# A change to a kernel

A Trainium2 kernel in raw Bass for eight cores. Each change is traced through the code before it is run; then its result is given, and at the end why.

## The reference

~~~python
import jax, jax.numpy as jnp
from jax import lax
import numpy as np
D_MODEL = 1024
BATCH = 4
SEQ = 4096
DEPTH = 1
N_Q_HEADS = 16
N_KV_HEADS = 4
HEAD_DIM = 64
Q_WIDTH = N_Q_HEADS * HEAD_DIM
KV_WIDTH = N_KV_HEADS * HEAD_DIM
WINDOW = 128
BLOCK = 128
GMLP_WIDTH = 1024
GMLP_GROUPS = 8
GMLP_GROUP_DIM = GMLP_WIDTH // GMLP_GROUPS
CHUNK = 128
D_FF = 4 * D_MODEL
LN_EPS = 1e-5
DEEPNORM_ALPHA = (2 * DEPTH) ** 0.25
DEEPNORM_BETA = (8 * DEPTH) ** -0.25
IN_SPLITS = (Q_WIDTH, KV_WIDTH, KV_WIDTH, 2 * GMLP_WIDTH, D_MODEL, D_MODEL)
IN_WIDTH = sum(IN_SPLITS)
kernel_name = "hybrid_swa_gmlp_gated_deepnorm"
def layer_norm(x, g, b):
    xf = x.astype(jnp.float32)
    mu = jnp.mean(xf, axis=-1, keepdims=True)
    var = jnp.mean(jnp.square(xf - mu), axis=-1, keepdims=True)
    y = (xf - mu) * lax.rsqrt(var + LN_EPS)
    return (y * g.astype(jnp.float32) + b.astype(jnp.float32)).astype(x.dtype)
def sliding_window_attention(q, k, v, sinks):
    B, S = q.shape[0], q.shape[1]
    nb = S // BLOCK
    grp = N_Q_HEADS // N_KV_HEADS
    qb = q.reshape(B, nb, BLOCK, N_KV_HEADS, grp, HEAD_DIM)
    kb = k.reshape(B, nb, BLOCK, N_KV_HEADS, HEAD_DIM)
    vb = v.reshape(B, nb, BLOCK, N_KV_HEADS, HEAD_DIM)
    pad = ((0, 0), (1, 0), (0, 0), (0, 0), (0, 0))
    k_band = jnp.concatenate([jnp.pad(kb, pad)[:, :-1], kb], axis=2)
    v_band = jnp.concatenate([jnp.pad(vb, pad)[:, :-1], vb], axis=2)
    scale = HEAD_DIM ** -0.5
    scores = jnp.einsum('bnqhgd,bnshd->bnhgqs', qb, k_band).astype(jnp.float32) * scale
    q_pos = jnp.arange(BLOCK)[:, None] + BLOCK
    k_pos = jnp.arange(2 * BLOCK)[None, :]
    diff = q_pos - k_pos
    band = (diff >= 0) & (diff < WINDOW)
    blk = jnp.arange(nb)[:, None, None]
    valid = (blk > 0) | (k_pos[None] >= BLOCK)
    mask = band[None] & valid
    scores = jnp.where(mask[None, :, None, None], scores, -jnp.inf)
    sink = sinks.astype(jnp.float32).reshape(N_KV_HEADS, grp)[None, None, :, :, None, None]
    m = jnp.maximum(jnp.max(scores, axis=-1, keepdims=True), sink)
    p = jnp.exp(scores - m)
    denom = jnp.sum(p, axis=-1, keepdims=True) + jnp.exp(sink - m)
    probs = (p / denom).astype(v.dtype)
    out = jnp.einsum('bnhgqs,bnshd->bnqhgd', probs, v_band)
    return out.reshape(B, S, Q_WIDTH)
def chunked_spatial_gating(z, ln_g, ln_b, w_s, b_s):
    B, S = z.shape[0], z.shape[1]
    nc = S // CHUNK
    u, v = jnp.split(z, 2, axis=-1)
    v = layer_norm(v, ln_g, ln_b)
    vc = v.reshape(B, nc, CHUNK, GMLP_GROUPS, GMLP_GROUP_DIM)
    causal = jnp.tril(jnp.ones((CHUNK, CHUNK), dtype=bool))
    w = jnp.where(causal[None], w_s, jnp.zeros((), w_s.dtype))
    mixed = jnp.einsum('gts,bnsgd->bntgd', w, vc) + b_s.T[None, None, :, :, None]
    return u * mixed.reshape(B, S, GMLP_WIDTH)
def token_mixer(x, w_in, b_in, sinks, g_ln_g, g_ln_b, g_w_s, g_b_s, w_br_a, w_br_g, w_out):
    B, S = x.shape[0], x.shape[1]
    h = jnp.einsum('bsd,de->bse', x, w_in) + b_in
    offs = np.cumsum(IN_SPLITS)[:-1].tolist()
    q, k, v, z, gate_a, gate_g = jnp.split(h, offs, axis=-1)
    q = q.reshape(B, S, N_Q_HEADS, HEAD_DIM)
    k = k.reshape(B, S, N_KV_HEADS, HEAD_DIM)
    v = v.reshape(B, S, N_KV_HEADS, HEAD_DIM)
    y_a = sliding_window_attention(q, k, v, sinks) @ w_br_a
    y_g = chunked_spatial_gating(jax.nn.gelu(z), g_ln_g, g_ln_b, g_w_s, g_b_s) @ w_br_g
    mix = jax.nn.sigmoid(gate_a) * y_a + jax.nn.sigmoid(gate_g) * y_g
    return mix @ w_out
def squared_relu_mlp(x, w_up, w_down):
    return jnp.square(jax.nn.relu(x @ w_up)) @ w_down
def setup_inputs(seed: int = 0) -> dict:
    key = jax.random.key(seed)
    ks = jax.random.split(key, 18)
    f32 = jnp.float32
    L = DEPTH
    def nrm(k, shape, s):
        return jax.random.normal(k, shape, f32) * s
    return {
        "x": jax.random.normal(ks[0], (BATCH, SEQ, D_MODEL), f32),
        "w_in": nrm(ks[1], (L, D_MODEL, IN_WIDTH), D_MODEL ** -0.5),
        "b_in": nrm(ks[2], (L, IN_WIDTH), 0.02),
        "attn_sinks": nrm(ks[3], (L, N_Q_HEADS), 0.5),
        "gmlp_ln_g": 1.0 + nrm(ks[4], (L, GMLP_WIDTH), 0.05),
        "gmlp_ln_b": nrm(ks[5], (L, GMLP_WIDTH), 0.02),
        "gmlp_w_s": nrm(ks[6], (L, GMLP_GROUPS, CHUNK, CHUNK), CHUNK ** -0.5),
        "gmlp_b_s": 1.0 + nrm(ks[7], (L, GMLP_GROUPS, CHUNK), 0.1),
        "w_branch_attn": nrm(ks[8], (L, Q_WIDTH, D_MODEL), Q_WIDTH ** -0.5),
        "w_branch_gmlp": nrm(ks[9], (L, GMLP_WIDTH, D_MODEL), GMLP_WIDTH ** -0.5),
        "w_out": nrm(ks[10], (L, D_MODEL, D_MODEL), DEEPNORM_BETA * D_MODEL ** -0.5),
        "ln1_g": 1.0 + nrm(ks[11], (L, D_MODEL), 0.05),
        "ln1_b": nrm(ks[12], (L, D_MODEL), 0.02),
        "w_up": nrm(ks[13], (L, D_MODEL, D_FF), D_MODEL ** -0.5),
        "w_down": nrm(ks[14], (L, D_FF, D_MODEL), DEEPNORM_BETA * D_FF ** -0.5),
        "ln2_g": 1.0 + nrm(ks[15], (L, D_MODEL), 0.05),
        "ln2_b": nrm(ks[16], (L, D_MODEL), 0.02),
    }
def reference(x, w_in, b_in, attn_sinks, gmlp_ln_g, gmlp_ln_b, gmlp_w_s, gmlp_b_s,
              w_branch_attn, w_branch_gmlp, w_out, ln1_g, ln1_b, w_up, w_down, ln2_g, ln2_b):
    for l in range(DEPTH):
        mixed = token_mixer(x, w_in[l], b_in[l], attn_sinks[l], gmlp_ln_g[l], gmlp_ln_b[l],
                            gmlp_w_s[l], gmlp_b_s[l], w_branch_attn[l], w_branch_gmlp[l], w_out[l])
        x = layer_norm(DEEPNORM_ALPHA * x + mixed, ln1_g[l], ln1_b[l])
        x = layer_norm(DEEPNORM_ALPHA * x + squared_relu_mlp(x, w_up[l], w_down[l]), ln2_g[l], ln2_b[l])
    return x
~~~

## The kernel

This version passes the check below. Parts that the changes do not touch are left out, as marked.

~~~python
import contextlib
import numpy as np
import concourse.bass as bass
import concourse.mybir as mybir
from concourse.bass_utils import run_bass_kernel_spmd
F32 = mybir.dt.float32
BF16 = mybir.dt.bfloat16
AF = mybir.ActivationFunctionType
ALU = mybir.AluOpType
AX = mybir.AxisListType
D = 1024
SEQ = 4096
BATCH = 4
NCORES = 8
TOK = 2048
NB = 8
G = NB * 128
NG = TOK // G
NSLOT = 6
ALPHA = 2.0 ** 0.25
EPS = 1e-5
IN_W = 5632
DFF = 4096
NEG = -1.0e30
class Buf:
    __slots__ = ("name", "last_w", "readers")
    def __init__(self, name):
        self.name = name
        self.last_w = None
        self.readers = []
class Op:
    __slots__ = ("eng", "fn", "deps", "dma", "chan", "ndma", "signal", "ev_sem", "ev_val", "cost", "table")
    def __init__(self, eng, fn, dma, chan, ndma):
        self.eng = eng
        self.fn = fn
        self.deps = set()
        self.dma = dma
        self.chan = chan
        self.ndma = ndma
        self.signal = False
        self.ev_sem = None
        self.ev_val = None
        self.cost = 0.2
        self.table = None
ENGS = ("pe", "act", "dve", "pool", "sp")
class Prog:
    def __init__(self, nc, same_engine_sync=True):
        self.nc = nc
        self.ops = {e: [] for e in ENGS}
        self.same_engine_sync = same_engine_sync
    def op(self, eng, fn, reads=(), writes=(), dma=False, chan=None, ndma=1):
        o = Op(eng, fn, dma, chan, ndma)
        for b in reads:
            if b.last_w is not None:
                o.deps.add(b.last_w)
        for b in writes:
            if b.last_w is not None:
                o.deps.add(b.last_w)
            for r in b.readers:
                o.deps.add(r)
        for b in reads:
            b.readers.append(o)
        for b in writes:
            b.last_w = o
            b.readers = []
        o.deps.discard(o)
        if dma:
            if chan is None:
                chan = (list(writes) + list(reads))[0]
            o.chan = chan
        self.ops[eng].append(o)
        return o
    @staticmethod
    def alias_after(new_bufs, old_bufs):
        acc = []
        for b in old_bufs:
            if b.last_w is not None:
                acc.append(b.last_w)
            acc += b.readers
        for nb in new_bufs:
            nb.readers = nb.readers + acc
# ... lines 82 to 129 left out
    def build(self, final_waits=()):
        nc = self.nc
        self.schedule()
        for e in ENGS:
            for o in self.ops[e]:
                keep = set()
                for d in o.deps:
                    if d.dma:
                        keep.add(d)
                    elif d.eng == o.eng and not o.dma:
                        if o.eng == "pe":
                            continue
                        if self.same_engine_sync:
# ... lines 143 to 146 left out
                for d in keep:
                    d.signal = True
        for o in final_waits:
            o.signal = True
        chans = []
        seen = set()
        for e in ENGS:
            for o in self.ops[e]:
                if o.dma and id(o.chan) not in seen:
                    seen.add(id(o.chan))
                    chans.append(o.chan)
        with contextlib.ExitStack() as st:
            esem = {e: st.enter_context(nc.semaphore("s_" + e)) for e in ENGS if e != "sp"}
            csem = {id(c): st.enter_context(nc.semaphore("c_%d" % i)) for i, c in enumerate(chans)}
            ccount = {id(c): 0 for c in chans}
            for e in ENGS:
                cnt = 0
                for o in self.ops[e]:
                    if o.dma:
                        ccount[id(o.chan)] += 16 * o.ndma
                        o.ev_sem = csem[id(o.chan)]
                        o.ev_val = ccount[id(o.chan)]
                    elif o.signal:
                        cnt += 1
# ... lines 171 to 174 left out
            def run(eng_name, eng, tail=()):
                known = {}
                for o in prog.ops[eng_name]:
# ... lines 178 to 187 left out
                    r = o.fn(eng)
                    if o.dma:
                        rs = r if isinstance(r, (list, tuple)) else [r]
                        assert len(rs) == o.ndma
# ... lines 192 to 198 left out
            def _(eng):
                run("pe", eng)
            @block.scalar
            def _(eng):
                run("act", eng)
            @block.vector
            def _(eng):
                run("dve", eng)
            @block.gpsimd
            def _(eng):
                run("pool", eng)
            @block.sync
            def _(eng):
                run("sp", eng, tail=final_waits)
def build_program():
    nc = bass.Bass("TRN2", target_bir_lowering=False)
    def din(name, shape):
        return nc.dram_tensor(name, list(shape), F32, kind="ExternalInput").ap()
# ... lines 217 to 233 left out
    amask0_d = din("amask0", [128, 256])
    ident_d = din("ident", [128, 128])
    y_d = nc.dram_tensor("y", [TOK, D], F32, kind="ExternalOutput").ap()
    w_in_v = w_in_d.rearrange("(k p) n -> p k n", p=128)
# ... lines 238 to 243 left out
    with contextlib.ExitStack() as st:
        def sb(name, shape, dt=F32):
            return st.enter_context(nc.sbuf_tensor(name, list(shape), dt))
        P = Prog(nc)
# ... lines 248 to 252 left out
        VW = 66
        KD = 4 * (G + 128)
# ... lines 255 to 264 left out
        brow = sb("brow_s", [128, 256])
        identb = sb("identb", [128, 128], BF16)
        sinks = sb("sinks_s", [128, 16])
        negsink = sb("negsink", [128, 16])
        negsk4 = sb("negsk4", [128, 4])
        mhalf = sb("mhalf", [128, 1])
        NST = 4
        lst = sb("lst", [128, NST, 16])
        amx = sb("amx", [128, 3, 8])
        bes = sb("bes", [128, 3, 32])
        den = sb("den", [128, 2, 8])
        ps = st.enter_context(nc.psum_tensor("ps", [128, 8, 512], F32))
        r1b = reg1[:].bitcast(BF16)
        uT = r1b[:, 8192:16384].rearrange("p (e t) -> p e t", e=8)
        vln = r1b[:, 0:8192].rearrange("p (b f) -> p b f", b=NB)
        mixb = reg1[:].rearrange("p (h e t) -> p h e t", h=2, e=8)
        x1 = reg1[:].rearrange("p (b f) -> p b f", b=NB)
        sgT = reg2
        x1T = reg2
        attnT = reg3
        qT = reg4
        mixT = reg4
        hreg = [reg3, reg4]
        kdT = regK[:, 0:KD].rearrange("p (h t) -> p h t", h=4)
        Vaug = regK[:, KD:].rearrange("p (b h w) -> p b h w", b=NB + 1, h=4)
        rK32 = regK[:, 0:6144].bitcast(F32)
        xres = [rK32[:, i * 1024:(i + 1) * 1024] for i in range(3)]
        bzv = rK32[:, 0:1024]
        B_ps = [Buf("ps%d" % i) for i in range(8)]
        B_h = [Buf("h%d" % i) for i in range(12)]
        B_ring = [[Buf("ring%d" % i)] for i in range(NSLOT)]
        B_st = [Buf("st%d" % i) for i in range(NST)]
        B_amx = [Buf("amx%d" % i) for i in range(3)]
        B_bes = [Buf("bes%d" % i) for i in range(3)]
        B_den = [Buf("den%d" % i) for i in range(2)]
        B_ablk = [Buf("ablk%d" % i) for i in range(2)]
        B_ln = Buf("ln")
        C = {n: Buf(n) for n in ("bcol", "hgate", "brow", "ident", "sinks", "wsT", "tril", "Cg", "wsTb", "masks", "mhalf", "ones")}
        def h2(i):
            return scr[:, i:i + 2, :].rearrange("p a n -> p (a n)"), [B_h[i], B_h[i + 1]]
        def h1(i):
            return scr[:, i, :], [B_h[i]]
        cyc = {}
        def rot(name, n):
            v = cyc.get(name, 0)
            cyc[name] = (v + 1) % n
            return v
        pool = {"banks": list(range(8)), "i": 0}
        def set_banks(banks):
            pool["banks"] = banks
            pool["i"] = 0
        def bank():
            b = pool["banks"][pool["i"] % len(pool["banks"])]
            pool["i"] += 1
            return b
        def bank2():
            while pool["banks"][pool["i"] % len(pool["banks"])] % 2:
                pool["i"] += 1
            b = bank()
            bank()
            return b
        def flat2(b):
            return ps[:, b:b + 2, :].rearrange("p b n -> p (b n)")
        def timed(o, cost, table=None):
            o.cost = cost
            o.table = table
            return o
        def width(ap):
            n = 1
            for d_ in ap.shape[1:]:
                n *= d_
            return n
        def dve_cost(ap):
            return 0.17 + width(ap) / 940.0
        def tt(out, in0, in1, op, R, W, eng="dve"):
            return timed(P.op(eng, lambda e: e.tensor_tensor(out=out, in0=in0, in1=in1, op=op), reads=R, writes=W), dve_cost(out))
        def stt(out, in0, scalar, in1, op0, op1, R, W):
            return timed(P.op("dve", lambda e: e.scalar_tensor_tensor(out=out, in0=in0, scalar=scalar, in1=in1, op0=op0, op1=op1),
                              reads=R, writes=W), dve_cost(out))
        def ts(out, in0, s1, op0, R, W, s2=None, op1=None):
            if op1 is None:
                return timed(P.op("dve", lambda e: e.tensor_scalar(out=out, in0=in0, scalar1=s1, scalar2=None, op0=op0), reads=R, writes=W), dve_cost(out))
            return timed(P.op("dve", lambda e: e.tensor_scalar(out=out, in0=in0, scalar1=s1, scalar2=s2, op0=op0, op1=op1), reads=R, writes=W),
                         0.17 + width(out) / 1500.0)
        def act(out, in_, func, R, W, bias=0.0, scale=1.0):
            tab = "gelu" if func == AF.Gelu_apprx_tanh else "exp" if func == AF.Exp else None
            return timed(P.op("act", lambda e: e.activation(out=out, in_=in_, func=func, bias=bias, scale=scale), reads=R, writes=W),
                         0.28 + width(out) / 1120.0, tab)
        def cp(out, in_, R, W):
            return timed(P.op("dve", lambda e: e.tensor_copy(out=out, in_=in_), reads=R, writes=W), 0.17 + width(out) / 1500.0)
        def ld(dst, src, W, after=()):
            o = timed(P.op("sp", lambda e: e.dma_start(out=dst, in_=src), writes=W, dma=True), width(dst) / 600.0)
            o.deps.update(after)
            return o
        def mm8(out, lhs, rhs, R, W):
            pairs = [(lhs(k), rhs(k)) for k in range(8)]
            def f(e):
                r = None
                for k, (a, b) in enumerate(pairs):
                    r = e.matmul(out, lhsT=a, rhs=b, start=(k == 0), stop=(k == 7))
                return r
            return timed(P.op("pe", f, reads=R, writes=W), 8 * 0.216 * width(out) / 512)
        def cols(view, c0):
            return lambda e, s: [e.dma_start(out=s[:, :].rearrange("p (k n) -> p k n", k=8), in_=view[:, :, c0:c0 + 512])], 1
        def pair(vA, cA, vB, cB):
            def f(e, s):
                dA = s[:, 0:2048].rearrange("p (k n) -> p k n", k=8)
                dB = s[:, 2048:4096].rearrange("p (k n) -> p k n", k=8)
                return [e.dma_start(out=dA, in_=vA[:, :, cA:cA + 256]), e.dma_start(out=dB, in_=vB[:, :, cB:cB + 256])]
            return f, 2
        def down(f0):
            return lambda e, s: [e.dma_start(out=s[:, :].rearrange("p (f n) -> p f n", f=4), in_=w_down_v[:, f0:f0 + 4, :])], 1
# ... lines 377 to 389 left out
        def ring_pump():
            while rs["free"] and rs["next"] < len(stream):
                cid, (loader, ndma) = stream[rs["next"]]
                rs["next"] += 1
                s = rs["free"].pop(0)
                rs["where"][cid] = s
                new = Buf("ringn")
                Prog.alias_after([new], B_ring[s])
                B_ring[s] = [new]
                timed(P.op("pool", (lambda loader, s: lambda e: loader(e, ring[s]))(loader, s), writes=[new], dma=True, ndma=ndma,
                           chan=ring_chan[s]), 6.7)
        ring_chan = [Buf("ringc%d" % i) for i in range(NSLOT)]
        def acquire(cid):
            ring_pump()
            s = rs["where"][cid]
            return ring[s], B_ring[s]
        def w8(cid):
            s, b = acquire(cid)
            return s[:, :].rearrange("p (k n) -> p k n", k=8), b
        def w8p(cid, hf):
            s, b = acquire(cid)
            return s[:, hf * 2048:(hf + 1) * 2048].rearrange("p (k n) -> p k n", k=8), b
        def release(cid):
            s = rs["where"].pop(cid)
            rs["free"].append(s)
            ring_pump()
        B_x = {"h": [Buf("xh")], 0: [Buf("x0_%d" % i) for i in range(4)], 1: [Buf("x1")]}
        def load_x(g, part):
            lo, hi = {"h": (0, 128), 0: (128, 640), 1: (640, 1152)}[part]
            timed(P.op("pool", lambda e: [e.dma_start(out=xT[:, :, lo:hi], in_=xT_v[:, :, g * G + lo:g * G + hi])],
                       writes=B_x[part], dma=True, ndma=1, chan=B_x[part][0]), 6.7 * (hi - lo) / 512)
        B_bzv = Buf("bzv")
        B_cst = Buf("cst")
# ... lines 423 to 439 left out
        for kp in range(4):
            k0, k1 = 2 * kp, 2 * kp + 2
            casts.append(cp(xT[:, k0:k1, 128:640], stage[2 * kp][0].rearrange("p (k n) -> p k n", k=2), [stage[2 * kp][1]], [B_x[0][kp]]))
            act(ring[0][:, k0 * 512:k1 * 512], stage[2 * kp + 1][0], AF.Copy, [stage[2 * kp + 1][1]], [B_ring[0][kp]])
        def first_x(th, kp):
            lo, k0, k1 = 128 + th * 512, 2 * kp, 2 * kp + 2
            timed(P.op("pool", lambda e: e.dma_start(out=xT[:, k0:k1, lo:lo + 512], in_=xT_v[:, k0:k1, lo:lo + 512]),
                       writes=[B_x[th][kp]], dma=True), 1.65)
        def first_w(s, kp):
            k0, k1 = 2 * kp, 2 * kp + 2
            o = P.op("pool", lambda e: e.dma_start(out=ring[s][:, k0 * 512:k1 * 512].rearrange("p (k n) -> p k n", k=2),
                                                   in_=w_in_v[:, k0:k1, 2560 + s * 512:3072 + s * 512]),
                     writes=[B_ring[s][kp]], dma=True)
            timed(o, 1.65).deps.add(casts[1])
        for kp in range(4):
            first_w(1, kp)
# ... lines 456 to 463 left out
        def load_consts(after):
            ld(t01, wsT_d.rearrange("p g t -> p (g t)"), [B_cst], after)
            ld(t2, trilT_d[:, :], [B_cst])
            ld(idf, ident_d[:, :], [B_cst])
            ld(Cg[:].rearrange("p g t -> p (g t)"), bs_d[:, :], [C["Cg"]])
            ld(brow[:], brow_d[:, :], [C["brow"]])
            ld(masks[:, 0, :], amask_d[:, :], [C["masks"]])
            ld(masks[:, 1, :], amask0_d[:, :], [C["masks"]])
            ld(sinks[:], sinks_d[:, :], [C["sinks"]])
        def prepare_consts():
            tt(wsTb[:], t01.rearrange("p (g t) -> p g t", g=8), t2.unsqueeze(1).broadcast_to([128, 8, 128]), ALU.mult,
               [B_cst], [C["wsTb"]])
            cp(identb[:], idf, [B_cst], [C["ident"]])
            P.op("dve", lambda e: e.memset(ones, 1.0), writes=[C["ones"]])
        def spatial_bias():
            b = bank2()
            def fC(e):
                e.matmul(ps[:, b, :], lhsT=ones, rhs=wsTb[:, 0:4, :].rearrange("p g t -> p (g t)"), start=True, stop=True)
                return e.matmul(ps[:, b + 1, :], lhsT=ones, rhs=wsTb[:, 4:8, :].rearrange("p g t -> p (g t)"), start=True, stop=True)
            timed(P.op("pe", fC, reads=[C["ones"], C["wsTb"]], writes=[B_ps[b], B_ps[b + 1]]), 0.45)
            for gi in range(8):
                stt(Cg[:, gi, :], ps[:, b + gi // 4, (gi % 4) * 128:(gi % 4 + 1) * 128], bcol[:, 40 + gi:41 + gi], Cg[:, gi, :],
                    ALU.mult, ALU.add, [B_ps[b + gi // 4], C["bcol"], C["Cg"]], [C["Cg"]])
            ts(negsink[:], sinks[:], -1.0, ALU.mult, [C["sinks"]], [C["sinks"]])
            P.op("dve", lambda e: e.tensor_reduce(out=negsk4[:], in_=negsink[:].rearrange("p (h j) -> p h j", h=4), axis=AX.X, op=ALU.min),
                 reads=[C["sinks"]], writes=[C["sinks"]])
        def load_ln(idx):
            ld(lnbuf[:], lnrep_d[:, 2 * idx:2 * idx + 2, :], [B_ln])
        def ln_stats(src, R, eps, halves=(0, 1), s=None):
            if s is None:
                s = rot("st", NST)
            t, b = lst[:, s, :], B_st[s]
            for h in halves:
                timed(P.op("dve", (lambda h: lambda e: e.bn_stats(out=t[:, h * 6:h * 6 + 6], in_=src[:, h * 512:(h + 1) * 512]))(h), reads=R, writes=[b]), 0.79)
            if 1 in halves:
                timed(P.op("dve", lambda e: e.bn_aggr(out=t[:, 12:14], in_=t[:, 0:12]), reads=[b], writes=[b]), 0.31)
                ts(t[:, 14:15], t[:, 13:14], eps, ALU.add, [b], [b])
                timed(P.op("pool", lambda e: e.tensor_tensor(out=t[:, 15:16], in0=t[:, 14:15], in1=mhalf[:, 0:1], op=ALU.pow),
                           reads=[b, C["mhalf"]], writes=[b]), 1.3)
            return s
        def pipeline(n, stages, skew, hook=None):
            for t in range(n + max(skew)):
                for fn, sk in zip(stages, skew):
                    if 0 <= t - sk < n:
                        fn(t - sk)
                if hook is not None:
                    hook(t)
        out_ops = []
        def group(g, prev, bzv_buf):
# ... lines 513 to 519 left out
            else:
# ... lines 521 to 525 left out
                B_bzv = prev["bzv"]
            set_banks(list(range(8)))
            wz0, bz0 = w8((g, "zv", 0))
            wz1, bz1 = w8((g, "zv", 1))
            wz = [wz0, wz1]
            zc = [dict() for _ in range(NB)]
            def zv_evac(blk, b2):
                zt, bzt = h2(6 + 2 * rot("zt", 3))
                tt(zt, flat2(b2), bzv, ALU.add, [B_ps[b2], B_ps[b2 + 1], B_bzv], bzt)
                act(zt, zt, AF.Gelu_apprx_tanh, bzt, bzt)
                zc[blk] = (zt, bzt)
            def zv_A(blk):
                b2 = bank2()
                xs = slice(128 + blk * 128, 256 + blk * 128)
                mm8(ps[:, b2, :], lambda k: xT[:, k, xs], lambda k: wz[0][:, k, :], bz0 + B_x[blk // 4], [B_ps[b2]])
                mm8(ps[:, b2 + 1, :], lambda k: xT[:, k, xs], lambda k: wz[1][:, k, :], bz1 + B_x[blk // 4], [B_ps[b2 + 1]])
                zv_evac(blk, b2)
            def zv_B(blk):
                zt, bzt = zc[blk]
                zc[blk] = (zt, bzt, ln_stats(zt, bzt, EPS))
            def zv_C(blk):
                zt, bzt, s = zc[blk]
                t = lst[:, s, :]
                ts(vln[:, blk, :], zt, t[:, 12:13], ALU.subtract, bzt + [B_st[s]], [B_vln[blk]], t[:, 15:16], ALU.mult)
            def zv_half(th, half, kps, evac):
                for kp in kps:
                    def fz(e, kp=kp):
                        r = None
                        for k in (2 * kp, 2 * kp + 1):
                            for b4 in range(4):
                                c0 = 128 + th * 512 + b4 * 128
                                r = e.matmul(ps[:, 4 * half + b4, :], lhsT=xT[:, k, c0:c0 + 128], rhs=wz[half][:, k, :],
                                             start=(k == 0), stop=(k == 7))
                        return r
                    o = timed(P.op("pe", fz, reads=[B_x[th][kp], B_ring[half][kp]], writes=B_ps[4 * half:4 * half + 4]), 1.73)
                if evac:
                    for b4 in range(4):
# ... lines 563 to 567 left out
                        if half == 1:
                            act(zt, zt, AF.Gelu_apprx_tanh, bzt, bzt)
                return o
            if g == 0:
                zv_half(0, 0, range(2), False)
                zv_half(0, 0, range(2, 3), False)
                zv_half(0, 0, range(3, 4), True)
                zv_half(0, 1, range(4), True)
                rest = []
                for b4 in range(4):
# ... lines 578 to 585 left out
                zv_half(1, 1, range(1, 3), False)
                zv_half(1, 0, range(3, 4), True)
                zv_half(1, 1, range(3, 4), True)
                rest = [lambda: zv_B(4), lambda: [zv_B(5), zv_C(4)], lambda: [zv_B(6), zv_C(5)], lambda: [zv_B(7), zv_C(6)],
                        lambda: [zv_C(7), prepare_consts()], spatial_bias]
# ... lines 591 to 595 left out
            def zu(e_, th):
                w, bw = w8((g, "zu", e_ // 4))
                b = bank()
                mm8(ps[:, b, :], lambda k: w[:, k, (e_ % 4) * 128:(e_ % 4 + 1) * 128], lambda k: xT[:, k, 128 + th * 512:640 + th * 512],
                    bw + B_x[th], [B_ps[b]])
                act(uT[:, e_, th * 512:(th + 1) * 512], ps[:, b, :], AF.Gelu_apprx_tanh, [B_ps[b], C["bcol"]], [B_uT[e_][th]],
                    bias=bcol[:, 8 + e_:9 + e_])
            def spatial(gi, th):
                b = bank()
                def f(e):
                    r = None
                    for b4 in range(4):
                        r = e.matmul(ps[:, b, b4 * 128:(b4 + 1) * 128], lhsT=vln[:, th * 4 + b4, gi * 128:(gi + 1) * 128], rhs=wsTb[:, gi, :],
                                     start=True, stop=True)
                    return r
                timed(P.op("pe", f, reads=B_vln[th * 4:th * 4 + 4] + [C["wsTb"]], writes=[B_ps[b]]), 0.23)
                tq, btq = h1(rot("tq", 3))
                stt(tq.rearrange("p (a t) -> p a t", a=4), ps[:, b, :].rearrange("p (a t) -> p a t", a=4), bcol[:, 32 + gi:33 + gi],
                    Cg[:, gi, :].unsqueeze(1).broadcast_to([128, 4, 128]), ALU.mult, ALU.add, [B_ps[b], C["bcol"], C["Cg"]], btq)
# ... lines 615 to 626 left out
            B_V = [Buf("V") for _ in range(NB + 2)]
# ... lines 628 to 630 left out
            for c_ in range(2):
                for ip, (part, t0, n) in enumerate((("h", 0, 128), (0, 128, 512), (1, 640, 512))):
                    b = bank()
                    mm8(ps[:, b, 0:n], lambda k: wkv[:, k, c_ * 128:(c_ + 1) * 128], lambda k: xT[:, k, t0:t0 + n], bkv + B_x[part], [B_ps[b]])
                    for half in range(2):
                        hk = 2 * c_ + half
                        pr = slice(half * 64, half * 64 + 64)
                        po = slice(64 - half * 64, 128 - half * 64)
                        for i, pd in enumerate((pr, po)):
                            if half == 0:
                                act(kdT[pd, hk, t0:t0 + n], ps[pr, b, 0:n], AF.Identity, [B_ps[b], C["bcol"]], [B_kd[hk][ip + 3 * i]], bias=bcol[pr, 48 + hk:49 + hk])
                            else:
                                ts(kdT[pd, hk, t0:t0 + n], ps[pr, b, 0:n], bcol[pr, 48 + hk:49 + hk], ALU.add, [B_ps[b], C["bcol"]], [B_kd[hk][ip + 3 * i]])
                if c_ == 0:
                    for e_ in (4, 5):
                        for th in range(2):
                            spatial(e_, th)
            P.op("pool", lambda e: e.memset(Vaug[:, :, :, 64:65], 1.0), writes=[B_V[NB + 1]])
            for b0 in (0, 1, 3, 5, 7):
                if b0 in (1, 5):
# ... lines 651 to 654 left out
                def fv(e, b0=b0, nb_=nb_, b=b):
                    r = None
                    for i in range(nb_):
                        for k in range(8):
                            r = e.matmul(ps[:, b, i * 256:(i + 1) * 256], lhsT=xT[:, k, (b0 + i) * 128:(b0 + i + 1) * 128], rhs=wkv[:, k, 256:512],
                                         start=(k == 0), stop=(k == 7))
                    return r
                timed(P.op("pe", fv, reads=bkv + (B_x["h"] if b0 == 0 else B_x[0] if b0 < 5 else B_x[1]), writes=[B_ps[b]]), 0.87 * nb_)
                tt(Vaug[:, b0:b0 + nb_, :, 0:64], ps[:, b, 0:nb_ * 256].rearrange("p (b h d) -> p b h d", b=nb_, h=4),
                   brow[:].rearrange("p (h d) -> p h d", h=4).unsqueeze(1).broadcast_to([128, nb_, 4, 64]), ALU.add,
                   [B_ps[b], C["brow"]], B_V[b0:b0 + nb_])
            release((g, "kv", 0))
            B_q = [[Buf("q") for _ in range(2)] for _ in range(8)]
            B_at = [Buf("at0"), Buf("at1")]
            if prev is None:
                Prog.alias_after(B_at, [B_cst, C["ones"]])
            else:
                for th in range(2):
                    Prog.alias_after([B_at[th]], prev["h"][0][th])
                    Prog.alias_after([b_[th] for b_ in B_q], prev["h"][1][th])
            B_mb = [[Buf("mb") for _ in range(2)] for _ in range(8)]
            for th in range(2):
                Prog.alias_after([m[th] for m in B_mb], B_vln if th == 0 else [b for u in B_uT for b in u])
            B_mT = [Buf("mT0"), Buf("mT1")]
            gate = {}
            def q_unit(e_, th):
                w, bw = w8((g, "q", e_ // 4))
                b = bank()
                mm8(ps[:, b, :], lambda k: w[:, k, (e_ % 4) * 128:(e_ % 4 + 1) * 128], lambda k: xT[:, k, 128 + th * 512:640 + th * 512],
                    bw + B_x[th], [B_ps[b]])
                act(qT[:, th, e_, :], ps[:, b, :], AF.Identity, [B_ps[b], C["bcol"]], [B_q[e_][th]], bias=bcol[:, e_:e_ + 1])
            def gate_unit(kind, e_, th):
                w, bw = w8p((g, kind, e_ // 2), 0)
                b = bank()
                mm8(ps[:, b, :], lambda k: w[:, k, (e_ % 2) * 128:(e_ % 2 + 1) * 128], lambda k: xT[:, k, 128 + th * 512:640 + th * 512],
                    bw + B_x[th], [B_ps[b]])
                tg, btg = h1(9 + rot("tg", 3))
                c0 = (0 if kind == "ga" else 8) + e_
                act(tg, ps[:, b, :], AF.Tanh, [B_ps[b], C["hgate"]], btg, bias=hgate[:, c0:c0 + 1], scale=0.5)
                gate[kind, e_, th] = (tg, btg)
            def branch_unit(kind, e_, th):
                w, bw = w8p((g, kind, e_ // 2), 1)
                b = bank()
                src, bs_ = (sgT, B_sg[th]) if kind == "gb" else (attnT, B_at[th])
                mm8(ps[:, b, :], lambda k: w[:, k, (e_ % 2) * 128:(e_ % 2 + 1) * 128], lambda k: src[:, th, k, :], bw + [bs_], [B_ps[b]])
                tg, btg = gate.pop((kind, e_, th))
                if kind == "gb":
                    stt(mixb[:, th, e_, :], tg, 1.0, ps[:, b, :], ALU.add, ALU.mult, btg + [B_ps[b]], [B_mb[e_][th]])
                else:
                    stt(tg, tg, 1.0, ps[:, b, :], ALU.add, ALU.mult, btg + [B_ps[b]], btg)
                    tt(mixT[:, th, e_, :], tg, mixb[:, th, e_, :], ALU.add, btg + [B_mb[e_][th]], [B_mT[th]])
            for e_ in range(8):
                q_unit(e_, 0)
            dense = []
            qs = [lambda e_=e_: q_unit(e_, 1) for e_ in range(8)]
            def rel(cid):
                return lambda: release(cid)
            gbs = []
            for e_ in range(8):
                for th in range(2):
                    gbs.append([lambda e_=e_, th=th: gate_unit("gb", e_, th)])
                    gbs.append([lambda e_=e_, th=th: branch_unit("gb", e_, th)])
                if e_ % 2 == 1:
                    gbs[-1].append(rel((g, "gb", e_ // 2)))
            gas = []
            for e_ in range(8):
                gas.append([lambda e_=e_: gate_unit("ga", e_, 0)])
                gas.append([lambda e_=e_: branch_unit("ga", e_, 0)])
            for i, q_ in enumerate(qs):
                dense.append([q_] if i < 7 else [q_, rel((g, "q", 0)), rel((g, "q", 1))])
                dense.append(gbs.pop(0))
            dense += gbs
            set_banks([5, 6, 7])
            units = [(th, hk, b) for th in range(2) for hk in range(4) for b in range(4)]
            NU = len(units)
            cx = [dict() for _ in units]
            def att_S(t):
                th, hk, bb = units[t]
                blk = th * 4 + bb
                def f(e):
                    r = None
                    for cb in range(2):
                        for b_ in range(2):
                            hq = hk * 4 + cb * 2 + b_
                            base = (hq % 2) * 64
                            r = e.matmul(ps[:, b_, cb * 256:(cb + 1) * 256], lhsT=qT[base:base + 64, th, hq // 2, bb * 128:(bb + 1) * 128],
                                         rhs=kdT[base:base + 64, hk, blk * 128:blk * 128 + 256], start=True, stop=True)
                    return r
                P.op("pe", f, reads=[B_q[2 * hk][th], B_q[2 * hk + 1][th]] + B_kd[hk], writes=[B_ps[0], B_ps[1]]).cost = 0.5
                ms, bms = h2(2 * rot("ms", 2))
                mi = 1 if (g == 0 and blk == 0) else 0
                ai = (t // 4) % 3
                mx = amx[:, ai, :]
                o = P.op("dve", lambda e: e.tensor_tensor_reduce(
                    out=ms.rearrange("p (j s) -> p j s", j=4), in0=flat2(0).rearrange("p (j s) -> p j s", j=4),
                    in1=masks[:, mi, :].unsqueeze(1).broadcast_to([128, 4, 256]), scale=1.0, scalar=-3.0e38, op0=ALU.add, op1=ALU.max,
                    accum_out=mx[:, bb:bb + 1]), reads=[B_ps[0], B_ps[1], C["masks"]], writes=bms + [B_amx[ai]])
                o.cost = 1.43
                stt(mx[:, 4 + bb:5 + bb], mx[:, bb:bb + 1], -0.125, negsk4[:, hk:hk + 1], ALU.mult, ALU.min, [B_amx[ai], C["sinks"]], [B_amx[ai]])
                pt, bpt = h1(4 + rot("P", 3))
                p16 = pt.bitcast(BF16)
                act(p16, ms, AF.Exp, bms + [B_amx[ai]], bpt, bias=mx[:, 4 + bb:5 + bb], scale=0.125)
                cx[t].update(p16=p16, bpt=bpt)
                if bb == 3:
                    bt = bes[:, ai, :]
                    P.op("pool", lambda e: e.tensor_tensor(
                        out=bt[:, 0:16].rearrange("p (b j) -> p b j", b=4), in0=negsink[:, hk * 4:hk * 4 + 4].unsqueeze(1).broadcast_to([128, 4, 4]),
                        in1=mx[:, 4:8].unsqueeze(2).broadcast_to([128, 4, 4]), op=ALU.subtract), reads=[B_amx[ai], C["sinks"]], writes=[B_bes[ai]])
                    act(bt[:, 16:32], bt[:, 0:16], AF.Exp, [B_bes[ai]], [B_bes[ai]], scale=-1.0)
            def att_T(t):
                c = cx[t]
                b = 2 + rot("ptb", 2)
                PTp = ps[:, b, :].bitcast(BF16).rearrange("p (j c q) -> p j c q", j=4, c=2)
                def f(e):
                    r = None
                    for j in range(4):
                        pj = (j % 2) * 2 + j // 2
                        for cc in range(2):
                            r = e.transpose(out=PTp[:, j, cc, :], in_=c["p16"][:, pj * 256 + cc * 128:pj * 256 + (cc + 1) * 128], identity=identb[:])
                    return r
                timed(P.op("pe", f, reads=c["bpt"] + [C["ident"]], writes=[B_ps[b]]), 0.45)
                pts, bpts = h1(7 + rot("PT", 2))
                c["pts"] = pts.bitcast(BF16).rearrange("p (j c q) -> p j c q", j=4, c=2)
                c["bpts"] = bpts
                act(pts.bitcast(BF16), ps[:, b, :].bitcast(BF16), AF.Copy, [B_ps[b]], bpts)
            def att_V(t):
                th, hk, bb = units[t]
                blk = th * 4 + bb
                c = cx[t]
                Ov = ps[:, 4, 0:512].rearrange("p (j w) -> p j w", w=128)
                def f(e):
                    r = None
                    for j in range(4):
                        for cc in range(2):
                            r = e.matmul(Ov[:, j, 0:65], lhsT=c["pts"][:, j, cc, :], rhs=Vaug[:, blk + cc, hk, 0:65], start=(cc == 0), stop=(cc == 1))
                    return r
                timed(P.op("pe", f, reads=c["bpts"] + [B_V[blk], B_V[blk + 1], B_V[NB + 1]], writes=[B_ps[4]]), 0.25)
                c["Ov"] = Ov
            def att_C(t):
                th, hk, bb = units[t]
                c = cx[t]
                ai = (t // 4) % 3
                di = t % 2
                d = den[:, di, :]
                Ov = c["Ov"]
                tt(d[:, 0:4], Ov[:, :, 64:65].rearrange("p j o -> p (j o)"), bes[:, ai, 16 + bb * 4:20 + bb * 4], ALU.add, [B_ps[4], B_bes[ai]], [B_den[di]])
                P.op("dve", lambda e: e.reciprocal(out=d[:, 4:8], in_=d[:, 0:4]), reads=[B_den[di]], writes=[B_den[di]])
                bi = (t // 4) % 2
                tt(ablk[:, bi, bb, :].rearrange("p (j d) -> p j d", j=4), Ov[:, :, 0:64], d[:, 4:8].unsqueeze(2).broadcast_to([128, 4, 64]), ALU.mult,
                   [B_ps[4], B_den[di]], [B_ablk[bi]])
            def att_A(t):
                th, hk, bb = units[t]
                if bb != 3:
                    return
                bi = (t // 4) % 2
                b = 2 + rot("ptb", 2)
                AT = ps[:, b, :].bitcast(BF16).rearrange("p (e q) -> p e q", e=2)
                def f(e):
                    r = None
                    for e2 in range(2):
                        for b4 in range(4):
                            r = e.transpose(out=AT[:, e2, b4 * 128:(b4 + 1) * 128], in_=ablk[:, bi, b4, e2 * 128:(e2 + 1) * 128], identity=identb[:])
                    return r
                timed(P.op("pe", f, reads=[B_ablk[bi], C["ident"]], writes=[B_ps[b]]), 0.45)
                cp(attnT[:, th, 2 * hk:2 * hk + 2, :], AT, [B_ps[b]], [B_at[th]])
            SK = 5
            NT = NU + SK
            todo = dense + gas
            per = len(dense + gas[:6]) / NT
            done = 0
            for t in range(NT):
                if 0 <= t - 4 < NU:
                    att_C(t - 4)
                if t < NU:
                    att_S(t)
                nxt = min(int(round((t + 1) * per)), len(todo))
                part = todo[done:nxt]
                done = nxt
                cut = (len(part) + 1) // 2
                for it in part[:cut]:
                    for f_ in it:
                        f_()
                if 0 <= t - 2 < NU:
                    att_T(t - 2)
                if 0 <= t - 5 < NU:
                    att_A(t - 5)
                for it in part[cut:]:
                    for f_ in it:
                        f_()
                if 0 <= t - 3 < NU:
                    att_V(t - 3)
                if t == NU:
                    for th in range(2):
                        Prog.alias_after([B_mT[th]], [b_[th] for b_ in B_q])
            todo = todo[done:]
            B_xr = [Buf("xr%d" % i) for i in range(3)]
            Prog.alias_after(B_xr, B_kv)
            B_x1 = [Buf("x1_%d" % b) for b in range(NB)]
            B_x1T = [Buf("x1T%d" % b) for b in range(NB)]
            Prog.alias_after(B_x1T, B_sg)
            load_ln(0)
            def load_xres(blk):
                row0 = g * G + blk * 128
                ld(xres[blk % 3], x_d[row0:row0 + 128, :], [B_xr[blk % 3]])
            for blk in range(3):
                load_xres(blk)
            set_banks(list(range(8)))
            for it in todo:
                for f_ in it:
                    f_()
            Prog.alias_after(B_x1[0:4], [m[0] for m in B_mb])
            oc = [dict() for _ in range(NB)]
            def o_A(blk):
                th, bb = blk // 4, blk % 4
                b2 = bank2()
                for half in range(2):
                    w, bw = w8((g, "o", half))
                    mm8(ps[:, b2 + half, :], lambda k: mixT[:, th, k, bb * 128:(bb + 1) * 128], lambda k: w[:, k, :], bw + [B_mT[th]], [B_ps[b2 + half]])
                r1, br1 = h2(2 * rot("r1", 3))
                stt(r1, xres[blk % 3], 2.0 * ALPHA, flat2(b2), ALU.mult, ALU.add, [B_xr[blk % 3], B_ps[b2], B_ps[b2 + 1]], br1)
                if blk + 3 < NB:
                    load_xres(blk + 3)
                oc[blk] = (r1, br1, ln_stats(r1, br1, 4.0 * EPS))
            def ln_affine(r, br, s, out, bout):
                t = lst[:, s, :]
                stt(r, r, t[:, 12:13], lnbuf[:, 0, :], ALU.subtract, ALU.mult, br + [B_st[s], B_ln], br)
                stt(out, r, t[:, 15:16], lnbuf[:, 1, :], ALU.mult, ALU.add, br + [B_st[s], B_ln], bout)
            def o_B(blk):
                r1, br1, s = oc[blk]
                ln_affine(r1, br1, s, x1[:, blk, :], [B_x1[blk]])
            def o_K(blk):
                xb, bxb = h1(6 + rot("xb", 3))
                act(xb.bitcast(BF16), x1[:, blk, :], AF.Copy, [B_x1[blk]], bxb)
                oc[blk] = (xb.bitcast(BF16), bxb)
            def o_C(blk):
                th, bb = blk // 4, blk % 4
                xb, bxb = oc[blk]
                b = bank()
                XT = ps[:, b, :].bitcast(BF16).rearrange("p (e t) -> p e t", e=8)
                def f(e):
                    r = None
                    for e_ in range(8):
                        r = e.transpose(out=XT[:, e_, :], in_=xb[:, e_ * 128:(e_ + 1) * 128], identity=identb[:])
                    return r
                timed(P.op("pe", f, reads=bxb + [C["ident"]], writes=[B_ps[b]]), 0.45)
                act(x1T[:, th, :, bb * 128:(bb + 1) * 128], XT, AF.Copy, [B_ps[b]], [B_x1T[blk]])
            B_hT = [[[Buf("hT") for _ in range(2)] for _ in range(16)] for _ in range(2)]
            def up_unit(fh, fi, th):
                fidx = fh * 16 + fi
                w, bw = w8((g, "up", fidx // 4))
                b = bank()
                mm8(ps[:, b, :], lambda k: w[:, k, (fidx % 4) * 128:(fidx % 4 + 1) * 128], lambda k: x1T[:, th, k, :], bw + B_x1T[th * 4:th * 4 + 4], [B_ps[b]])
                sq, bsq = h1(9 + rot("sq", 3))
                act(sq, ps[:, b, :], AF.Square, [B_ps[b]], bsq)
                stt(hreg[fi // 8][:, th, fi % 8, :], ps[:, b, :], 0.0, sq, ALU.is_gt, ALU.mult, [B_ps[b]] + bsq, [B_hT[fh][fi][th]])
            for e_ in range(8):
# ... lines 911 to 954 left out
            def mlp(fh, ups):
# ... lines 956 to 968 left out
                def dmm(blk, b2, quarter, halves):
                    th, bb = blk // 4, blk % 4
                    def f(e):
                        r = None
                        for fi in range(quarter * 4, quarter * 4 + 4):
                            for half in halves:
                                r = e.matmul(ps[:, b2 + half, :], lhsT=hreg[fi // 8][:, th, fi % 8, bb * 128:(bb + 1) * 128],
                                             rhs=wd[quarter][:, fi % 4, half * 512:(half + 1) * 512], start=(fi == 0), stop=(fi == 15))
                        return r
                    o = P.op("pe", f, reads=dsl[quarter][1] + [B_hT[fh][fi][th] for fi in range(quarter * 4, quarter * 4 + 4)],
                             writes=[B_ps[b2 + h] for h in halves])
                    o.cost = 0.864 * len(halves)
                def d_A(blk):
                    b2 = bank2()
                    xb_ = x1[:, blk, :]
                    if fh == 0:
# ... lines 985 to 987 left out
                        return
                    r2, br2 = h2(2 * rot("r2", 3))
                    if g == NG - 1 and blk == NB - 1:
                        s = None
# ... lines 992 to 1003 left out
                def d_C(blk):
# ... lines 1005 to 1007 left out
                    if g == NG - 1 and blk == NB - 1:
# ... lines 1009 to 1011 left out
                        for half in range(2):
                            hs = slice(half * 512, (half + 1) * 512)
                            stt(r2[:, hs], r2[:, hs], t[:, 15:16], lnbuf[:, 1, hs], ALU.mult, ALU.add, [br2[half], B_st[s], B_ln], [br2[half]])
                            out_ops.append(P.op("sp", (lambda hs: lambda e: e.dma_start(out=y_d[row0:row0 + 128, hs], in_=r2[:, hs]))(hs),
                                                reads=[br2[half]], dma=True))
                    else:
                        ln_affine(r2, br2, s, r2, br2)
                        out_ops.append(P.op("sp", lambda e: e.dma_start(out=y_d[row0:row0 + 128, :], in_=r2), reads=br2, dma=True))
                if fh == 0:
                    for blk in range(NB):
# ... lines 1022 to 1033 left out
        P.build(final_waits=out_ops)
    mybir.codegen_inst_isa_subclasses(nc)
    return nc
def _rep(v, n=128):
    return np.ascontiguousarray(np.broadcast_to(np.asarray(v, np.float32)[None], (n,) + tuple(np.shape(v))))
# ... lines 1039 to 1065 left out
    ident = f(np.eye(128, dtype=np.float32))
# ... lines 1067 to 1096 left out
~~~

## The check

Each version is built for the chip and then run in the instruction-level simulator with its race detector on. The run must end, and the outputs must be finite and agree with the reference within bounds. A version can fail by a data race, a semaphore race, a deadlock, NaN or inf, wrong values, a read of memory that it has not written, or a refusal by the build. The simulator fills memory that was never written with NaN and refuses most reads of bytes that still belong to an earlier tile. The race detector takes semaphore waits and drains, with what follows from them, as order. Queue order serves between TensorE's matmuls and transposes, except in the row-tile case below; on another engine it does not order a compute instruction's write after an earlier compute instruction's read, whatever the distance. It also counts as data races, when nothing orders them, two engines on one PSUM bank and 32-partition quadrant, reads included; two matmuls from different row tiles of one tiling mode into one bank and quadrant; and two Pool instructions in which different Q7 cores both read or both write the same 16 partitions, the cores being counted from each operand's start partition. A wait on an engine's compute instruction covers its earlier compute instructions. Most reads of SBUF or PSUM bytes last written under another tensor's name are refused, padding included.

## Change 1, to the kernel above

~~~diff
--- before.py
+++ after.py
@@ -299,6 +299,7 @@
         B_den = [Buf("den%d" % i) for i in range(2)]
         B_ablk = [Buf("ablk%d" % i) for i in range(2)]
         B_ln = Buf("ln")
+        B_pt = [Buf("ptc%d" % i) for i in range(2)]
         C = {n: Buf(n) for n in ("bcol", "hgate", "brow", "ident", "sinks", "wsT", "tril", "Cg", "wsTb", "masks", "mhalf", "ones")}
         def h2(i):
             return scr[:, i:i + 2, :].rearrange("p a n -> p (a n)"), [B_h[i], B_h[i + 1]]
@@ -724,7 +725,7 @@
                 dense.append([q_] if i < 7 else [q_, rel((g, "q", 0)), rel((g, "q", 1))])
                 dense.append(gbs.pop(0))
             dense += gbs
-            set_banks([5, 6, 7])
+            set_banks([3, 5, 6, 7])
             units = [(th, hk, b) for th in range(2) for hk in range(4) for b in range(4)]
             NU = len(units)
             cx = [dict() for _ in units]
@@ -763,20 +764,11 @@
                     act(bt[:, 16:32], bt[:, 0:16], AF.Exp, [B_bes[ai]], [B_bes[ai]], scale=-1.0)
             def att_T(t):
                 c = cx[t]
-                b = 2 + rot("ptb", 2)
-                PTp = ps[:, b, :].bitcast(BF16).rearrange("p (j c q) -> p j c q", j=4, c=2)
-                def f(e):
-                    r = None
-                    for j in range(4):
-                        pj = (j % 2) * 2 + j // 2
-                        for cc in range(2):
-                            r = e.transpose(out=PTp[:, j, cc, :], in_=c["p16"][:, pj * 256 + cc * 128:pj * 256 + (cc + 1) * 128], identity=identb[:])
-                    return r
-                timed(P.op("pe", f, reads=c["bpt"] + [C["ident"]], writes=[B_ps[b]]), 0.45)
                 pts, bpts = h1(7 + rot("PT", 2))
-                c["pts"] = pts.bitcast(BF16).rearrange("p (j c q) -> p j c q", j=4, c=2)
+                pt3 = pts.bitcast(BF16).rearrange("p (c q) -> p c q", c=8)
+                c["pts"] = pt3.rearrange("p (j c) q -> p j c q", j=4)
                 c["bpts"] = bpts
-                act(pts.bitcast(BF16), ps[:, b, :].bitcast(BF16), AF.Copy, [B_ps[b]], bpts)
+                timed(P.op("sp", lambda e: e.dma_start_transpose(out=pt3, in_=c["p16"]), reads=c["bpt"], writes=bpts, dma=True, chan=B_pt[t % 2]), 1.7)
             def att_V(t):
                 th, hk, bb = units[t]
                 blk = th * 4 + bb
@@ -786,7 +778,7 @@
                     r = None
                     for j in range(4):
                         for cc in range(2):
-                            r = e.matmul(Ov[:, j, 0:65], lhsT=c["pts"][:, j, cc, :], rhs=Vaug[:, blk + cc, hk, 0:65], start=(cc == 0), stop=(cc == 1))
+                            r = e.matmul(Ov[:, j, 0:65], lhsT=c["pts"][:, (j % 2) * 2 + j // 2, cc, :], rhs=Vaug[:, blk + cc, hk, 0:65], start=(cc == 0), stop=(cc == 1))
                     return r
                 timed(P.op("pe", f, reads=c["bpts"] + [B_V[blk], B_V[blk + 1], B_V[NB + 1]], writes=[B_ps[4]]), 0.25)
                 c["Ov"] = Ov
@@ -807,7 +799,7 @@
                 if bb != 3:
                     return
                 bi = (t // 4) % 2
-                b = 2 + rot("ptb", 2)
+                b = 2
                 AT = ps[:, b, :].bitcast(BF16).rearrange("p (e q) -> p e q", e=2)
                 def f(e):
                     r = None
@@ -817,14 +809,14 @@
                     return r
                 timed(P.op("pe", f, reads=[B_ablk[bi], C["ident"]], writes=[B_ps[b]]), 0.45)
                 cp(attnT[:, th, 2 * hk:2 * hk + 2, :], AT, [B_ps[b]], [B_at[th]])
-            SK = 5
+            SK = 6
             NT = NU + SK
             todo = dense + gas
             per = len(dense + gas[:6]) / NT
             done = 0
             for t in range(NT):
-                if 0 <= t - 4 < NU:
-                    att_C(t - 4)
+                if 0 <= t - 5 < NU:
+                    att_C(t - 5)
                 if t < NU:
                     att_S(t)
                 nxt = min(int(round((t + 1) * per)), len(todo))
@@ -834,15 +826,15 @@
                 for it in part[:cut]:
                     for f_ in it:
                         f_()
-                if 0 <= t - 2 < NU:
-                    att_T(t - 2)
-                if 0 <= t - 5 < NU:
-                    att_A(t - 5)
+                if 0 <= t - 1 < NU:
+                    att_T(t - 1)
+                if 0 <= t - 6 < NU:
+                    att_A(t - 6)
                 for it in part[cut:]:
                     for f_ in it:
                         f_()
-                if 0 <= t - 3 < NU:
-                    att_V(t - 3)
+                if 0 <= t - 4 < NU:
+                    att_V(t - 4)
                 if t == NU:
                     for th in range(2):
                         Prog.alias_after([B_mT[th]], [b_[th] for b_ in B_q])
~~~

### Trace

1. Hunks in order.
- `B_pt`: two new `Buf` objects, used only as DMA channels, so two more semaphores.
- `set_banks([3, 5, 6, 7])`: bank 3 joins the dense pool during attention.
- `att_T`: eight PE transposes into bank 2/3 and an ACT copy become one `dma_start_transpose` on `sp`, from `p16` (`scr` slots 4–6) to `pts` (slots 7–8), channel `B_pt[t % 2]`.
- `att_V`: the lhsT index j becomes `(j % 2) * 2 + j // 2`.
- `att_A`: fixed on bank 2.
- `SK` goes from 5 to 6. Skews: C 4→5, T 2→1, A 5→6, V 3→4.

2. Operands of the transpose. `pt` is 512 fp32, so `p16` is [128,1024] bf16; `pt3` is [128,8,128] bf16. The dtype is 2-byte, the partition dim is 128, the destination is SBUF, and the issuer is SP. The Trainium skill's DMA page asks for exactly these: HWDGE, 2-byte, a multiple of 16, 32-byte alignment. A slot is 2048 bytes, so alignment follows if `scr` starts aligned; its allocation is left out. Whether the builder accepts the 3-D `out` form cannot be read from the printed lines, so a small refusal risk stays open.

3. Block order. The old code put input block `pj*2+cc` at (j, cc), with `pj = (j % 2) * 2 + j // 2`. If the transpose puts 128-column block c at `pt3[:, c, :]`, then (pj, cc) is block `2*pj+cc`. The new `att_V` reads `[:, (j % 2) * 2 + j // 2, cc, :]`, giving pj = 0,2,1,3 for j = 0..3. The permutation moved from writer to reader and agrees.

4. Transpose streams. The Trainium skill's DMA page warns that transposes from two streams in flight together corrupt each other. The only transposes printed are these, all from `sp`, hence one stream. The other SP transfers are plain loads and stores.

5. P slots. S(t) writes slot 4 + t%3 in trip t, and T(t) is recorded in trip t+1. S(t+3) is recorded in trip t+3, after T(t). `reads=c["bpt"]` makes that DMA a reader, and `build` keeps every `d.dma` dependency. The exp overwrite waits for the transpose to finish, so this place holds.

6. PT slots. `h1(7 + rot("PT", 2))` gives T(0) slot 7, T(1) slot 8, T(2) slot 7, T(3) slot 8. The question is whether V(t) is recorded before T(t+2). First trips under the new skews:
- trip 1: T(0) → slot 7
- trip 2: T(1) → slot 8
- trip 3: T(2) → slot 7
- trip 4: T(3) → slot 8, then V(0) reads `c["pts"]`, slot 7

V(0) is therefore recorded after T(2) has been recorded as the writer of slot 7. Before the change T(t) came in trip t+2, V(t) in t+3 and T(t+2) in t+4, so two slots sufficed. Now T leads V by three trips and precedes it within a trip; four slots would be live.

7. Can the dependency code protect V(0)? `c["bpts"]` is `[B_h[7]]`, the same object for every use of the slot. When T(2) is recorded, `B_h[7].readers` does not contain V(0), which does not exist yet; T(2) depends only on T(0) as last writer. When V(0) is recorded, `b.last_w` is T(2), so V(0) waits for T(2). Any schedule that respects these dependencies makes V(0) read unit 2's probabilities. The omitted `schedule` can move ops, but not V(0) ahead of T(2) without breaking that dependency. This is certain and ordered, hence not a race.

8. A middle trip and the end. In trip 14, T(13) goes to slot 8, and V(10) reads slot 7, last written by T(12). V(10) belongs to block 2 of its head, while unit 12 is block 0 of the next KV head. At the end, trip 32 issues T(31); V(28) in that trip gets T(30), and V(29) in trip 33 gets T(31). V(30) and V(31) happen to read their own data. Thirty of 32 units per group are wrong.

9. Effect on the values. V(0) multiplies unit 2's exponentials by `Vaug[:, 0..1, hk]`. Column 64 (the ones) sums the same wrong exponentials, while `bes` adds unit 0's sink term. All are finite and positive, so `reciprocal` produces no inf. The first block of a sequence should mask its previous block through `masks[:, 1, :]`, but gets a probability matrix made with mask 0. Every attention row of those units carries another block's weights, and early rows, which have few keys, differ strongly. The branch goes through `w_br_a` and `w_out` into the residual, so the output error should be percent-level or more.

10. Semaphores. `B_pt[t % 2]` matches the slot parity, since 32 units per group keep `rot` aligned. T(t+2) waits for T(t) through the write-after-write dependency, so no two transfers are in flight on one channel. T(t+4) waits for V(t) as a reader, after V's wait on T(t+2). Increments and waits are ordered.

11. Other rotations under the longer skews. `ablk`: C(4j..4j+3) falls in trips 4j+5..4j+8, A in 4j+9; C(4j+8), which reuses the slot, in 4j+13. `amx`/`bes` with three slots are rewritten from trip 4j+12, after the last C at 4j+8. Bank 4: V(t) ends trip t+4, and C(t) opens t+5 before V(t+1). All hold.

12. Banks. Bank 3 is used only through `bank()` and bank 2 only by `att_A`, both through `B_ps`; no `bank2()` appears in the attention units. Dense has 40 items and `per` = 46/38, so the first `ga` branch (item 41) comes in trip 34. That is after A(15) in trip 21 and after the alias at t = 32. No fault.

13. Weighing. The PT ring of two slots against a lead of three trips is certain on every schedule: synchronisation is complete, but it names the wrong writer. No race, deadlock or unwritten read was found beside it. The builder's acceptance of the 3-D transpose is the only rival and is unconfirmed. The forecast is a run that ends with finite but wrong outputs.

Verdict before the run: it gives wrong values (chance of passing: 3 in 100).

### Result

The version gave wrong values.

~~~text
output 0 (4, 4096, 1024): relative error 4.499e-02 (under 2e-2 is asked for); farthest at (2, 257, 5): -1.0421925783157349 for -0.22031967341899872
~~~

## Trying a fix

Steps 6 to 8 found it. In the message, batch 2, row 257 is row 1 of block 2, where V(2) reads T(4), the next KV head's block 0, giving -1.042 for -0.220 and 4.499e-02 overall. Both slots hold if V(t) is recorded before T(t+2).

~~~diff
--- before.py
+++ after.py
@@ -827,6 +827,8 @@
                     for f_ in it:
                         f_()
-                if 0 <= t - 1 < NU:
-                    att_T(t - 1)
+                if 0 <= t - 4 < NU:
+                    att_V(t - 4)
+                if 0 <= t - 2 < NU:
+                    att_T(t - 2)
                 if 0 <= t - 6 < NU:
                     att_A(t - 6)
@@ -834,6 +836,4 @@
                     for f_ in it:
                         f_()
-                if 0 <= t - 4 < NU:
-                    att_V(t - 4)
                 if t == NU:
                     for th in range(2):
~~~

V(t) and T(t+2) now share trip t+4, with V first, so the slot's overwrite waits for its reader. T(t) in trip t+2 still precedes S(t+3), which reuses the P slot. C(t) opens trip t+5 before V(t+1), so bank 4 holds. No slot or bank is added. The remaining risk is a block order in the 3-D DMA transpose that the wrong slot hid; it looks small. Chance of passing: 88 in 100.

The patched version passed the check.

The run confirms the order V(t) before T(t+2), and the block order with it; the patched version was not run on a chip. The patch cures the fault and gives up one trip of T's lead. With T left in trip t+1, V(t) recorded before T(t+3) in trip t+4, a third slot, taken from `rot("tg", 3)`, and a third `B_pt` channel, indexed `t % 3`, would be another place. A third slot alone would not do, since in change 1 T(t+3) is recorded before V(t). "V(2) reads T(4)" covers KV head 0 only: the farthest element mixes all heads, and V(14) takes block 4. Its row-to-block mapping rests on left-out lines.

## Why change 1 failed

The rule comes from the code: `op` takes the latest recorded writer, so a read recorded after its slot's next writer waits, correctly, for the wrong one. The original skews had V(t) in trip t+3 and T(t+2) in t+4, and that order protected the two tiles. A chip that honours these waits would read the same wrong tile, so it would be harmed too (not run).

The trace in hindsight. Steps 6 and 7 decided it, and step 8's count of 30 wrong units per group holds.

Step 5's "S(t) writes slot 4 + t%3" holds in the first group only: `cyc` persists and 32 % 3 = 2, so the second group starts at slot 6, unless an unprinted line rotates "P". This does not alter the finding.

Step 2 rested on the left-out `scr` and on builder acceptance, and step 3 on an assumed block order. The failing version built and ran, and the patched version keeps the same transpose and index, which settles both doubts in the simulator only. Step 9's size was an estimate; 4.5 percent bears it out.

To carry over. When a change moves a producer earlier or a consumer later in a pipeline over rotating tiles, check that each consumer is recorded before the next producer of its slot; a dependency tracker that takes the latest recorded writer will order the wrong read without complaint.
